# A change to a kernel

A Trainium2 kernel in raw Bass. Each change is traced through the code before it is run; then its result is given, and at the end why.

## The inputs

From the reference program:

~~~python
D_MODEL = 1024
BATCH = 1
SEQ = 256
DEPTH = 2
HEAD_DIM = 64
SB_HEADS = (3 * D_MODEL) // (8 * HEAD_DIM)
FOX_HEADS = (3 * D_MODEL) // (8 * HEAD_DIM)
SB_DIM = SB_HEADS * HEAD_DIM
FOX_DIM = FOX_HEADS * HEAD_DIM
POOL_WINDOWS = (2, 4, 8, 16)
POOL_DIM = D_MODEL // 4
POOL_GROUP = POOL_DIM // len(POOL_WINDOWS)
MIX_DIM = SB_DIM + FOX_DIM + POOL_DIM
SPLIT_POINTS = [SB_DIM, 2 * SB_DIM, 3 * SB_DIM,
                3 * SB_DIM + FOX_DIM, 3 * SB_DIM + 2 * FOX_DIM, 3 * SB_DIM + 3 * FOX_DIM,
                3 * SB_DIM + 3 * FOX_DIM + FOX_HEADS]
C_IN = 3 * SB_DIM + 3 * FOX_DIM + FOX_HEADS + POOL_DIM
Q_BLOCK = 128
MEM_LEN = 256
XA_HEADS = 4
XA_HEAD_DIM = D_MODEL // XA_HEADS
D_FF = ((8 * D_MODEL // 3 + 255) // 256) * 256
N_EXPERTS = 8
TOP_K = 2
MOE_BLOCK = 256
N_DENSE = (DEPTH + 1) // 2
N_MOE = DEPTH // 2
EPS = 1e-6
kernel_name = 'hymba_sb_fox_pool_moe_trunk'
_drawn_inputs = setup_inputs
def setup_inputs(seed: int = 0) -> dict:
    key = jax.random.key(seed)
    ks = jax.random.split(key, 26)
    f32 = jnp.float32
    def nrm(k, shape, fan_in):
        return jax.random.normal(k, shape, f32) * (fan_in ** -0.5)
    def gain(k, shape):
        return 1.0 + 0.05 * jax.random.normal(k, shape, f32)
    return {
        'x': jax.random.normal(ks[0], (BATCH, SEQ, D_MODEL), f32),
        'mem': jax.random.normal(ks[1], (BATCH, MEM_LEN, D_MODEL), f32),
        'mix_norm_pre': gain(ks[2], (DEPTH, D_MODEL)),
        'mix_norm_post': gain(ks[3], (DEPTH, D_MODEL)),
        'w_in': nrm(ks[4], (DEPTH, D_MODEL, C_IN), D_MODEL),
        'b_forget': 2.0 + 0.5 * jax.random.normal(ks[5], (DEPTH, FOX_HEADS), f32),
        'pool_w': nrm(ks[6], (DEPTH, len(POOL_WINDOWS), POOL_GROUP, POOL_GROUP), POOL_GROUP),
        'pool_scale': 1.0 + 0.1 * jax.random.normal(ks[7], (DEPTH, POOL_DIM), f32),
        'w_out': nrm(ks[8], (DEPTH, MIX_DIM, D_MODEL), MIX_DIM),
        'xa_norm_pre': gain(ks[9], (DEPTH, D_MODEL)),
        'xa_norm_post': gain(ks[10], (DEPTH, D_MODEL)),
        'mem_norm': gain(ks[11], (DEPTH, D_MODEL)),
        'xa_wq': nrm(ks[12], (DEPTH, D_MODEL, D_MODEL), D_MODEL),
        'xa_wkv': nrm(ks[13], (DEPTH, D_MODEL, 2 * D_MODEL), D_MODEL),
        'xa_wo': nrm(ks[14], (DEPTH, D_MODEL, D_MODEL), D_MODEL),
        'ffn_norm_pre': gain(ks[15], (DEPTH, D_MODEL)),
        'ffn_norm_post': gain(ks[16], (DEPTH, D_MODEL)),
        'dense_w_gate': nrm(ks[17], (N_DENSE, D_MODEL, D_FF), D_MODEL),
        'dense_w_up': nrm(ks[18], (N_DENSE, D_MODEL, D_FF), D_MODEL),
        'dense_w_down': nrm(ks[19], (N_DENSE, D_FF, D_MODEL), D_FF),
        'router_w': nrm(ks[20], (N_MOE, D_MODEL, N_EXPERTS), D_MODEL),
        'moe_w_gate': nrm(ks[21], (N_MOE, N_EXPERTS, D_MODEL, D_FF), D_MODEL),
        'moe_w_up': nrm(ks[22], (N_MOE, N_EXPERTS, D_MODEL, D_FF), D_MODEL),
        'moe_w_down': nrm(ks[23], (N_MOE, N_EXPERTS, D_FF, D_MODEL), D_FF),
    }
def setup_inputs(seed=0):
    import zlib
    import numpy as np
    out = dict(_drawn_inputs(seed))
    spreads = {}
    factors = {}
    for name, (base, spread) in spreads.items():
        noise = np.random.default_rng([zlib.crc32(name.encode()), seed]).standard_normal(out[name].shape)
        drawn = base * np.exp(spread * noise) if base else spread * noise
        out[name] = __import__('jax').numpy.asarray(drawn.astype(out[name].dtype))
    for name, factor in factors.items():
        out[name] = (out[name] * factor).astype(out[name].dtype)
    return out
~~~

## The kernel

This version passes the check below. Parts that the changes do not touch are left out, as marked.

~~~python
from contextlib import ExitStack, nullcontext
import numpy as np
import concourse.bass as bass
from concourse import mybir
ALU = mybir.AluOpType
ACT = mybir.ActivationFunctionType
AX_X = mybir.AxisListType.X
F32 = mybir.dt.float32
F32R = mybir.dt.float32r
I32 = mybir.dt.int32
U32 = mybir.dt.uint32
P = 128
D = 1024
SEQ = 256
DEPTH = 2
KT = D // P
TT = SEQ // P
HD = 64
HEADS = 6
# ... lines 20 to 38 left out
PIECE = KT * FFC
PIECE_DMAS = 1
NORMS = 7
# ... lines 42 to 44 left out
QUARTER = P // 4
# ... lines 46 to 49 left out
GROUPS = 4
UNITS = ((1, 0, 6), (0, 0, 3), (3, 0, 6), (0, 3, 6), (2, 0, 6), (6, 0, 6), (5, 0, 3), (4, 0, 6), (5, 3, 6), (7, 0, 6))
COUNT_UNITS = len(UNITS)
STEPS_BEFORE = [sum(stop - start for _, start, stop in UNITS[:u]) for u in range(COUNT_UNITS + 1)]
STRAIGHT_OF = (3, 1, 1, 0, 0, 3, 1, 0)
STRAIGHT = {u: STRAIGHT_OF[expert] for u, (expert, _, _) in enumerate(UNITS)}
WIDE_SLOTS = {3: P + P // 4, 4: SEQ}
MOST = {0: QUARTER, 1: HALF_BLOCK, 2: P, **WIDE_SLOTS}
# ... lines 58 to 60 left out
ROW_PAIRS = KT // 2
FIRST_BY_ACT, FIRST_BY_DVE = (0, 2), (1, 3)
STAGES = [("mixT", 4), ("u", 2), ("f", 1), ("fqk", 6), ("sqk", 6), ("pool", 2), ("v", 4), ("out", 4),
          ("memT", 4), ("xk", 8), ("xv", 4), ("xaT", 4), ("xq", 8), ("xo", 4), ("ffT", 4)]
WIDE_BLOCKS = {"v": 1, "out": 2, "xv": 2, "xo": 2}
COUNT = dict(STAGES)
TURNED_BEFORE = {("out", 2): "memT", ("xv", 2): "xaT"}
ORDER = [(name, i) for name, count in STAGES if name not in TURNED_BEFORE.values() for i in range(count)]
for _before, _name in TURNED_BEFORE.items():
    _at = ORDER.index(_before)
    ORDER[_at:_at] = [(_name, i) for i in range(COUNT[_name])]
SPLIT_STAGES = ("mixT", "pool", "memT", "xaT", "ffT")
MIXED_IN_ORDER = [k for k in range(KT) if k % PAIRS < PAIRS - 1 or k >= 2 * PAIRS] + [PAIRS - 1, 2 * PAIRS - 1]
PIECE_STAGES = ("u", "fqk", "sqk", "v", "out", "xk", "xv", "xq", "xo")
def is_wide(name, i):
    return i // 2 < WIDE_BLOCKS.get(name, 0)
# ... lines 77 to 97 stand in the diff
    return numbers
BANK_OF = bank_numbers()
BEFORE_IN_BANK = [max((m for m in range(n) if BANK_OF[m] == BANK_OF[n]), default=None) for n in range(len(BANK_OF))]
C_IDENT, C_EPS, C_FIRST = 0, 128, 132
# ... lines 102 to 105 left out
G_MIX, G_XA, G_MEM, G_FF, G_POOL, G_ROWS = 0, 16, 32, 48, 64, 68
GAIN_OF = {"mixT": G_MIX, "xaT": G_XA, "memT": G_MEM, "ffT": G_FF}
C_MOE = (DEPTH - 1) * (PIECES + MIXER) + PIECES
TOTAL = C_MOE + MIXER * EXPERTS
def of_step(s):
    return 2 if s < WIDE_STEPS - 1 else 1
def in_stream():
    order = []
    for u, (_, start, stop) in enumerate(UNITS):
        for s in range(start, stop):
            for kind in ("gate", "up"):
                order += [(u, kind, s, i) for i in range(of_step(s))]
            if s > start:
                order += [(u, "down", s - 1, i) for i in range(of_step(s - 1))]
        order += [(u, "down", stop - 1, i) for i in range(of_step(stop - 1))]
    return order
# ... lines 122 to 125 left out
def piece(u, kind, s, i=0):
# ... lines 127 to 140 left out
def rows_at(u, s, where):
    _, start, stop = UNITS[u]
# ... lines 143 to 149 left out
def lay_out(given):
    pieces = np.zeros((TOTAL, P, PIECE), np.float32)
# ... lines 152 to 154 left out
    for layer in range(DEPTH):
# ... lines 156 to 163 left out
        for p, (stage, i, half) in enumerate(PIECE_TILES):
# ... lines 165 to 175 left out
    for u, (e, start, stop) in enumerate(UNITS):
        for s in range(start, stop):
            n = of_step(s)
            at = slice(s * WIDE, s * WIDE + n * FFC)
            for i in range(n):
                rows = slice(i * (D // n), (i + 1) * (D // n))
# ... lines 182 to 209 left out
def build(nc, a, out, consts_dram):
    with ExitStack() as ctx:
        def sb(name, shape, dt=F32):
            return ctx.enter_context(nc.sbuf_tensor(name, shape, dt))
        def sem(name):
            return ctx.enter_context(nc.semaphore(name))
        banks = ctx.enter_context(nc.psum_tensor("banks", [P, BANKS, HALF], F32))
        with ExitStack() as as_low:
            raw_low = as_low.enter_context(nc.sbuf_tensor("raw_low", [P, RAW, PIECE], F32R))
        raw = sb("raw", [P, RAW, PIECE])
        res = sb("res", [P, TT, D])
        cst = sb("cst", [P, C_KEPT])
        gcols = sb("gcols", [P, G_ROWS])
        stats = sb("stats", [P, 3, 2 * NORMS * DEPTH])
# ... lines 224 to 226 left out
        with ExitStack() as before_experts:
            w_high = before_experts.enter_context(nc.sbuf_tensor("w_high", [P, SPLIT, PIECE], F32R))
            w_low = before_experts.enter_context(nc.sbuf_tensor("w_low", [P, SPLIT, PIECE], F32R))
            rows = before_experts.enter_context(nc.sbuf_tensor("rows", [P, 2, 2 * KT * SEQ], F32R))
# ... lines 231 to 236 stand in the diff
            w_forget = before_experts.enter_context(nc.sbuf_tensor("w_forget", [P, DEPTH, KT, HEADS], F32))
            zeros = before_experts.enter_context(nc.sbuf_tensor("zeros", [P, D], F32))
        hT_high, hT_low = hT[:, 0:FPS, :], hT[:, FPS:2 * FPS, :]
        f_high, f_low = (hT[:, i, 0:KT * HEADS].rearrange("p (k h) -> p k h", k=KT) for i in range(2))
        with ExitStack() as as_low:
            added_low = as_low.enter_context(nc.sbuf_tensor("added_low", [P, ADDED, PIECE], F32R))
        added = sb("added", [P, ADDED, PIECE])
        with ExitStack() as as_parts:
            turned_parts = as_parts.enter_context(nc.sbuf_tensor("turned_parts", [P, 2, GROUPS, P], F32R))
        turned = sb("turned", [P, GROUPS, SEQ])
        slot_rows = sb("slot_rows", [P, 2, D])
# ... lines 248 to 250 left out
        with ExitStack() as in_dense:
            hT_end = in_dense.enter_context(nc.sbuf_tensor("hT_end", [P, 2 * FPS, SEQ], F32R))
        inner_odd = sb("inner_odd", [P, WIDE])
        with ExitStack() as as_parts:
            share_parts = as_parts.enter_context(nc.sbuf_tensor("share_parts", [P, 4096], F32R))
        after_heads = sb("after_heads", [P, 4096])
        with ExitStack() as as_low:
            rows_low = as_low.enter_context(nc.sbuf_tensor("rows_low", [P, 2, KT, SEQ], F32R))
        token_rows = sb("token_rows", [P, 2, KT, SEQ])
        rows_high = sb("rows_high", [P, KT, P], F32R)
# ... lines 261 to 266 stand in the diff
        neg_ones = early[:, C_NEG - C_KEPT:C_NEG + P - C_KEPT]
        ones = early[:, C_ONES - C_KEPT:C_ONES + SEQ - C_KEPT]
        strict = early[:, C_STRICT - C_KEPT:C_STRICT + TRI - C_KEPT]
# ... lines 270 to 277 left out
        def view(t, at, *dims):
            n = int(np.prod(dims))
            flat = t[:, at:at + n]
            if len(dims) == 1:
                return flat
            if len(dims) == 2:
                return flat.rearrange("p (a b) -> p a b", a=dims[0])
            return flat.rearrange("p (a b c) -> p a b c", a=dims[0], b=dims[1])
        def plain(t):
            return t.bitcast(F32)
        (x_high, x_low), (mix_high, mix_low) = (
            [view(rows[:, i, :], j * KT * SEQ, KT, SEQ) for j in range(2)] for i in range(2))
        x_high_f, x_low_f = plain(x_high), plain(x_low)
        qkT = view(phase, 0, 12, SEQ)
        vals = view(phase, 3072, TT, 2 * MIX)
        fox_p = view(phase, 4608, 2, TRI)
        fox_pT = view(phase, 5376, 2, TRI)
        sb_l = view(phase, 6144, 2, TRI)
        sb_keep = view(phase, 6912, 2, TRI)
        sb_w = view(phase, 7680, 2, TRI)
        forget = view(phase, 8448, 3, SEQ)
        mem_n = view(phase, 0, TT, D)
        xkT = view(phase, 0, KT, SEQ)
        xval = view(phase, 2048, TT, D)
# ... lines 302 to 307 stand in the diff
        inner = [inner_wide[:, 0, :], inner_odd[:, :]]
        inner_rest = [inner_wide[:, 1, i * P:(i + 1) * P] for i in range(2)]
        turned_rest = inner_wide[:, 1, 2 * P:3 * P]
        y_high = view(share_parts, 0, 2, D)
        place_rows = view(after_heads, 3072, TT, SEQ)
        spread = view(share_parts, 3584, 2, SEQ)
        gpre = after_heads[:, 0:D]
        xn_high = rows_low[:, 1, :, :].rearrange("p k s -> p (k s)").rearrange("p (t d) -> p t d", t=TT)
        xn_low = view(share_parts, D, TT, D)
        xT = view(after_heads, D, KT, SEQ)
        router_wide = view(after_heads, 3072, KT, QUARTER)
# ... lines 319 to 324 left out
        gpost = phase[:, 8192:9216]
        flat_xn = xn[:, :, :].rearrange("p t d -> p (t d)")
        fox_q = view(flat_xn, 0, HEADS, SEQ)
        fox_k = view(phase, 0, HEADS, SEQ)
# ... lines 329 to 340 left out
        bias_f = view(small, 28, DEPTH)
# ... lines 342 to 353 left out
        router = view(small, 208, KT, 8)
# ... lines 355 to 359 left out
        up_to_quarter = view(small, 80, 8)
        gate_slot = view(small, 204, 2)
        consts_in = sem("consts_in")
# ... lines 363 to 368 stand in the diff
        gpost_in = sem("gpost_in")
        raw_in = [sem(f"raw_in{s}") for s in range(RAW + ADDED)]
        h_kept, h_back = sem("h_kept"), sem("h_back")
# ... lines 372 to 376 left out
        tile_full = sem("tile_full")
# ... lines 378 to 380 left out
        tile_dve = sem("tile_dve")
# ... lines 382 to 394 left out
        fox_scored, fox_masked, fox_exp, fox_prob, fox_turned, fox_pt, fox_out, fox_high, fox_mix = (
            sem(f"fox_{n}") for n in ("scored", "masked", "exp", "prob", "turned", "pt", "out", "high", "mix"))
        sb_scored, sb_soft, sb_kept, sb_summed, sb_logw, sb_wt, sb_out, sb_high, sb_mix = (
            sem(f"sb_{n}") for n in ("scored", "soft", "kept", "summed", "logw", "wt", "out", "high", "mix"))
        xa_scored, xa_max, xa_exp, xa_prob, xa_turned, xa_pt, xa_out, xa_high, xa_mix = (
            sem(f"xa_{n}") for n in ("scored", "max", "exp", "prob", "turned", "pt", "out", "high", "mix"))
# ... lines 401 to 409 left out
        rest_silu, rest_hidden, rest_turned, rest_ready = (
            sem(f"rest_{n}") for n in ("silu", "hidden", "turned", "ready"))
# ... lines 412 to 427 left out
        more_turned, more_ready = sem("more_turned"), sem("more_ready")
        spread_full, spread_ready = sem("spread_full"), sem("spread_ready")
        sum_full, sum_added = sem("sum_full"), sem("sum_added")
# ... lines 431 to 437 stand in the diff
            for who, moved in enumerate((tile_act, tile_dve)):
                count = MOVER[:n].count(who)
# ... lines 440 to 446 stand in the diff
        def before_mixer(layer):
            return PIECES * (layer + 1)
        def wait_used(eng, layer, c, r):
# ... lines 450 to 455 left out
            if p < PIECES:
                stage, i, half = PIECE_TILES[p]
                if half:
                    eng.wait_ge(tile_full, tile(layer, stage, i + 1) + 1)
# ... lines 460 to 463 left out
        def halves_before(layer, p):
            first = [half == 0 for _, _, half in PIECE_TILES]
            return layer * sum(first) + sum(first[:p])
        def weights(at, *dims):
            return view(w_high[:, at, :], 0, *dims), view(w_low[:, at, :], 0, *dims)
        def parts_before(layer, stage):
            return (2 * COUNT["out"] + 2 * TT) * layer + (*NORMED, "y").index(stage) * COUNT["out"]
        def norm(layer, j):
            return NORMS * layer + (j + 1 if j else 0)
        def split_tile(layer, stage, i):
            src = banks[:, BANK_OF[tile(layer, stage, i)], :]
            if stage == "pool":
                g, d = G_POOL + 2 * layer + i, 2 * PAIRS + i
                return [(mix_high[:, d, :], src[:, 0:SEQ], gcols[:, g:g + 1], mix_low[:, d, :])]
            parts = []
            for j in range(2):
                d = 2 * i + j
# ... lines 481 to 486 stand in the diff
            src = banks[:, n_bank, 0:SEQ]
            if stage == "f":
                return move(forget[0:HEADS, 0, :], src[0:HEADS, :])
            if stage == "u":
                return move(u_pad[:, i, PAD:], src)
            if stage == "fqk":
                for h in (2 * (i % PAIRS), 2 * (i % PAIRS) + 1):
                    ins = move((fox_q if i < PAIRS else fox_k)[own_rows(h), h, :], src[own_rows(h), :],
                               HD ** -0.5 if i < PAIRS else 1.0)
                return ins
            if stage == "sqk":
                return move(qkT[:, 2 * PAIRS + i, :], src, HD ** -0.5 if i < PAIRS else 1.0)
            if stage == "xk":
                return move(xkT[:, i, :], src)
            if stage == "xq":
                return move(xqT[:, i, :], src, XHD ** -0.5)
            if stage == "ffT":
                pair = slice(2 * i, 2 * i + 2)
                return move(xT[:, pair, :].rearrange("p a b -> p (a b)"), banks[:, BANK_OF[tile(layer, stage, i)], :])
            dst = {"v": vals, "xv": xval}[stage]
# ... lines 507 to 509 left out
            return move(dst[:, i % 2, first:first + FFC], src)
# ... lines 511 to 638 left out
        def _(sp):
            for t in range(TT):
                sp.dma_start(h_res[:, t, :], a["x"][0, t * P:(t + 1) * P, :]).then_inc(x_in[t], 16)
            sp.dma_start(cst[:, 0:C_FIRST], consts_dram[:, 0:C_FIRST]).then_inc(ident_in, 16)
            def load_gpost(layer, q):
                if q == 0:
                    sp.wait_ge(sb_mix, PAIRS * (layer + 1))
                    sp.wait_ge(fox_mix, PAIRS * (layer + 1))
                else:
                    sp.wait_ge(h_ready, TT * (3 * layer + q))
                name = ("mix_norm_post", "xa_norm_post", "ffn_norm_post")[q]
                dst = gpost if (layer, q) != (DEPTH - 1, 2) else gpost_last
                sp.dma_start(dst, a[name][layer:layer + 1, :].to_broadcast([P, D])).then_inc(gpost_in, 16)
            def load(c, r=0, n=None):
                k = c - c_moe
                if k == 0:
                    sp.wait_ge(tile_full, after(DEPTH - 1, "xv"))
                if k == 8:
                    sp.wait_ge(tile_full, tile(DEPTH - 1, "xo", 1) + 1)
                if k == 10:
                    sp.wait_ge(first_half, halves_before(DEPTH - 1, last_pieces[1]) + 1)
                if k == 12:
                    sp.wait_ge(tile_full, after(DEPTH - 1, "xo"))
                if k == 16:
                    sp.wait_ge(h_kept, TT * 16)
                    sp.wait_ge(row_high, TT)
                if k >= len(ring):
                    wait_mixed(sp, c - len(ring))
                elif 2 <= k < 2 + RAW:
                    sp.wait_ge(low_ready, c - 2 - RAW + 1)
                elif RAW <= c < c_moe:
                    sp.wait_ge(low_ready, r * RAW + (c - RAW + 1))
                src = a["pieces"][bass.ds(n + c, 1), :, :].rearrange("o p n -> p (o n)") if n is not None else a["pieces"][c]
                sp.dma_start(raw_at(c), src).then_inc(raw_in[slot(c)], 16)
            def mixer(c):
                load(c)
                load(c + 1)
                with sp.Fori(0, (STEPS - 1) // 2) as n:
# ... lines 677 to 679 left out
            for layer in range(DEPTH):
                for p in range(PIECES):
                    if (layer, p) == (0, SPLIT):
                        sp.dma_start(cst[:, C_FIRST:C_KEPT], consts_dram[:, C_FIRST:C_KEPT]).then_inc(consts_in, 16)
# ... lines 684 to 690 stand in the diff
                c = first_piece(layer) + PIECES
                if layer == 0:
                    mixer(c)
                else:
                    for c in range(C_MOE, TOTAL):
                        load(c)
                if layer == DEPTH - 1:
                    wait_mixed(sp, TOTAL + 1 - len(ring))
                load_gpost(layer, 2)
            sp.wait_ge(h_kept, TT * 16)
            for t in range(TT):
                sp.dma_start(h_last[:, t, :], kept[t * P:(t + 1) * P, :]).then_inc(h_back, 16)
            sp.wait_ge(out_done, TT * 16)
        @block.gpsimd
        def _(pool):
# ... lines 706 to 722 left out
            for layer in range(DEPTH):
                wait_moved(pool, after(layer, "mixT"))
# ... lines 725 to 735 left out
                wait_moved(pool, after(layer, "u"))
                for c in range(2):
                    u = u_pad[:, c, :]
                    end = PAD + SEQ
                    def wider(dst, src, shift):
                        lo = 2 * shift - 1
                        chain(pool.tensor_tensor(dst[:, lo:end], src[:, lo:end], src[:, lo - shift:end - shift], ALU.add))
# ... lines 743 to 747 left out
                    for half, src in enumerate((run_a, run_b)):
                        rows = slice(64 * half, 64 * half + 64)
                        chain(pool.tensor_tensor(pool_r[rows, c, :], src[rows, PAD:end], inv_count[rows, c, :], ALU.mult))
                        ins = pool.tensor_tensor(pool_r[rows, c, :], pool_r[rows, c, :], u[rows, PAD:end], ALU.subtract)
                        chain(ins)
                pool.engine_nop().then_inc(pool_ready, 1)
# ... lines 754 to 759 stand in the diff
            pool.wait_ge(router_ready, 1)
            chain(pool.memset(router_wide, 0.0))
            for k in range(KT):
# ... lines 763 to 780 left out
            def load_rows(u):
                n = UNITS[u][0]
                for block in range(ROW_LOADS[u]):
                    count = (MOST[STRAIGHT[u]] if STRAIGHT[u] < 3 else P) if block == 0 else QUARTER
                    first_row = n * SEQ + block * P
                    pool.dma_start(slot_rows[0:count, block, :], by_slot[first_row:first_row + count, :]).then_inc(rows_in, 16)
# ... lines 787 to 806 left out
            pool.wait_ge(gpost_in, 16 * 3 * DEPTH)
# ... lines 808 to 810 left out
        def _(act):
# ... lines 812 to 816 left out
            def move(out_, in_, scale=1.0):
                return act.activation(out_, in_, ACT.Copy, scale=scale)
# ... lines 819 to 832 left out
            def rms_part(n, t, block, blocks, src):
# ... lines 834 to 840 left out
                if block < blocks - 1:
                    chain(act.activation(part_bias[:, t, block:block + 1], sums, ACT.Identity, bias=bias, scale=1.0 / D))
# ... lines 843 to 852 left out
            def take(layer, stage, i):
                n = tile(layer, stage, i)
                if splits(layer, stage):
                    act.wait_ge(tile_full, n + 1)
                    for dst, src, gain, _ in split_tile(layer, stage, i):
                        ins = move(dst, src, gain)
                    ins.then_inc(tile_high, 1)
                elif stage in NORMED:
                    act.wait_ge(tile_full, n + 1)
                    rms_part(norm(layer, 2 * NORMED.index(stage) + 1), i % 2, i // 2, 2, banks[:, BANK_OF[n], :])
                elif MOVER[n] == 0:
# ... lines 864 to 872 stand in the diff
                rms(n, 0, h_res)
                act.wait_ge(h_ready, made + TT)
                sums = stats[:, 0, 2 * n + 1:2 * n + 2]
# ... lines 876 to 878 left out
                for t in range(TT):
                    act.dma_start(kept[t * P:(t + 1) * P, :], h_res[:, t, :]).then_inc(h_kept, 16)
            def take_all(layer, stage, start=0, stop=BANKS, last_split=True):
# ... lines 882 to 890 stand in the diff
                        split_behind(layer, stage, i - 1)
            def split_behind(layer, stage, i=None, half=1):
                i = COUNT[stage] - 2 if i is None else i
                p = PIECE_TILES.index((stage, i, half)) + SPLIT
                if p < PIECES or layer < DEPTH - 1:
# ... lines 896 to 993 left out
            def take_rows(u, i, bank):
                act.wait_ge(gathered, TURNS_BEFORE[u] + i + 1)
                block, count, k0, k1 = row_turn(u, i)
                move(token_rows[:, u % 2, k0:k1, block * P:block * P + count],
                     view(banks[:, bank, :], 0, k1 - k0, count)).then_inc(x_ready, 1)
# ... lines 999 to 1011 left out
            def expert(e, groups):
# ... lines 1013 to 1033 left out
                def next_rows(s, where):
                    what = rows_at(e, s, where)
# ... lines 1036 to 1039 left out
                def take_output():
                    act.wait_ge(spread_ready, e + 1)
                    wait_mixed(act, piece(e, "down", last, of_step(last) - 1))
                    for high, _, src, of_slot in output_parts(e, groups):
                        move(high, src, of_slot).then_inc(y_high_ready, 1)
                def take_rest_output():
                    act.wait_ge(spread_ready, e + 1)
                    act.wait_ge(rest_done, piece(e, "down", last, of_step(last) - 1) - c_moe + 1)
                    high, _, src, of_slot = output_block(e, 1)
                    move(high, src, of_slot).then_inc(rest_high_ready, 1)
# ... lines 1050 to 1133 left out
            act.dma_start(gcols[:, :], a["gains"]).then_inc(vectors_in, 16)
            for layer in range(DEPTH):
# ... lines 1136 to 1151 left out
                wait_moved(act, after(layer, "f"))
# ... lines 1153 to 1167 left out
                heads(layer)
                split_behind(layer, "v")
                take_all(layer, "out")
                take_all(layer, "xk", 0, 2)
# ... lines 1172 to 1177 stand in the diff
                cross_front(layer, 1)
                split_behind(layer, "xq", 4)
                take_all(layer, "xq", 6, last_split=False)
                xa_heads(layer)
                split_behind(layer, "xq")
                take_all(layer, "xo", last_split=False)
                if layer < DEPTH - 1:
# ... lines 1185 to 1210 left out
            for t in range(TT):
                act.wait_ge(h_ready, TT * (3 * DEPTH - 1) + t + 1)
# ... lines 1213 to 1217 left out
        def _(dve):
# ... lines 1219 to 1236 left out
            def move(out_, in_, scale=1.0):
                return dve.tensor_scalar(out_, in_, scale, None, ALU.mult)
            def low(out_, in_, high, gain=None):
                if gain is None:
                    return dve.tensor_tensor(out_, in_, plain(high), ALU.subtract)
                return dve.scalar_tensor_tensor(out=out_, in0=in_, scalar=gain, in1=plain(high), op0=ALU.mult,
                                                op1=ALU.subtract)
            def split(layer, c, r=0):
                dve.wait_ge(high_ready, r * RAW + (c + 1))
                low(low_at(c), raw_at(c), high_at(c)).then_inc(low_ready, 1)
            def take(layer, stage, i):
                n = tile(layer, stage, i)
                if splits(layer, stage):
                    dve.wait_ge(tile_high, highs_before(n) + 1)
                    for high, src, gain, dst in split_tile(layer, stage, i):
                        ins = low(dst, src, high, gain)
                    ins.then_inc(tile_dve, 1)
                elif stage in NORMED:
                    q, t, at = NORMED.index(stage), i % 2, slice(i // 2 * HALF, (i // 2 + 1) * HALF)
# ... lines 1256 to 1258 left out
                    give_gain(res[:, t, at], banks[:, BANK_OF[n], :], at).then_inc(tile_dve, 1)
                    if i >= COUNT[stage] - TT:
                        dve.wait_ge(tile_dve, MOVER[:n + 1].count(1))
                        add_to_rows(t, res[:, t, :], inv_rms(norm(layer, 2 * q + 1), t))
                elif MOVER[n] == 1:
                    dve.wait_ge(tile_full, n + 1)
                    plain_tile(move, layer, stage, i).then_inc(tile_dve, 1)
# ... lines 1266 to 1278 stand in the diff
                        split_behind(layer, stage, i - 1)
            def split_behind(layer, stage, i=None, half=1):
                i = COUNT[stage] - 2 if i is None else i
                p = PIECE_TILES.index((stage, i, half)) + SPLIT
                if p < PIECES or layer < DEPTH - 1:
                    split(layer, first_piece(layer) + p)
            def decay(layer):
                fl, fa, fc = (forget[0:HEADS, r, :] for r in range(3))
                wait_moved(dve, after(layer, "f"))
# ... lines 1288 to 1318 left out
            def heads(layer):
                for i in range(1, HEADS + 2):
# ... lines 1321 to 1329 left out
                    if i >= 2 and i % 2 == 1:
                        pair = (i - 3) // 2
                        dve.wait_ge(sb_high, PAIRS * layer + pair + 1)
                        low(mix_low[:, pair, :], head_bank(layer, 7)[:, 0:SEQ], mix_high[:, pair, :]).then_inc(sb_mix, 1)
# ... lines 1334 to 1365 left out
            def take_hidden(n, last=False):
                dve.wait_ge(hT_half, n + 1)
                high, dst = hT_last if last else (hT_high, hT_low)
                low(dst, hidden, high).then_inc(hT_ready, 1)
# ... lines 1370 to 1421 left out
            def expert(e, groups):
# ... lines 1423 to 1436 left out
                def take_turned(s):
# ... lines 1438 to 1441 left out
                    elif groups == 1:
                        parts = halves_at(e, s)
# ... lines 1444 to 1455 left out
                def take_output():
                    for j, (high, rest, src, of_slot) in enumerate(output_parts(e, groups)):
                        dve.wait_ge(y_high_ready, 2 * e + j + 1)
                        low(rest, src, high, of_slot).then_inc(y_low_ready, 1)
                def take_rest_output():
                    dve.wait_ge(rest_high_ready, e + 1)
                    high, rest, src, of_slot = output_block(e, 1)
                    low(rest, src, high, of_slot).then_inc(rest_low_ready, 1)
# ... lines 1464 to 1475 left out
                def take_rest_turned():
                    dve.wait_ge(turned_high, step_of(e, last) + 1)
                    low(turned_parts[:, 1, 2:4, :], turned_of(last)[:, 2:4, :], turned_parts[:, 0, 2:4, :]).then_inc(hT_ready, 1)
# ... lines 1479 to 1487 left out
                def make_low(c, half):
# ... lines 1489 to 1491 left out
                    low(low_half(c, half), raw_half(c, half), high_half(c, half)).then_inc(half_low, 1)
                def split_expert():
                    dve.wait_ge(rows_high_ready, e + 1)
                    low(rows_low[:, e % 2, :, 0:P], token_rows[:, e % 2, :, 0:P], rows_high[:, :, :]).then_inc(rows_low_ready, 1)
# ... lines 1496 to 1554 left out
            def low_rows(pair):
                at = slice(pair * SEQ, (pair + 1) * SEQ)
                dve.wait_ge(row_high, TT)
                low(xn_low[:, :, at], xn[:, :, at], xn_high[:, :, at]).then_inc(row_low, 1)
# ... lines 1559 to 1629 left out
            for layer in range(DEPTH):
# ... lines 1631 to 1638 left out
                low(f_low, w_forget[:, layer, :, :], f_high).then_inc(forget_low, 1)
# ... lines 1640 to 1648 left out
                if layer == 0:
                    for k in range(KT):
                        g = G_FF + KT * (DEPTH - 1) + k
                        ins = dve.tensor_scalar(router[:, k, :], router[:, k, :], gcols[:, g:g + 1], None, ALU.mult)
# ... lines 1653 to 1661 left out
                heads(layer)
                split_behind(layer, "v")
                take_all(layer, "out")
                take_all(layer, "xk", 0, 2)
# ... lines 1666 to 1671 stand in the diff
                cross_front(layer, 1)
                split_behind(layer, "xq", 4)
                take_all(layer, "xq", 6, last_split=False)
                xa_heads(layer)
                split_behind(layer, "xq")
                take_all(layer, "xo", last_split=False)
                if layer < DEPTH - 1:
# ... lines 1679 to 1688 left out
                else:
# ... lines 1690 to 1693 left out
                    dve.wait_ge(gpost_in, 16 * 3 * DEPTH)
# ... lines 1695 to 1697 left out
                    give_gain(gained_rows[1], res[:, 1, :], slice(0, D), gpost_last).then_inc(gained, 1)
# ... lines 1699 to 1706 left out
        def _(pe):
            def bank(n):
                m = BEFORE_IN_BANK[n]
                if m is not None:
                    pe.wait_ge((tile_act, tile_dve)[MOVER[m]], MOVER[:m + 1].count(MOVER[m]))
                return banks[:, BANK_OF[n], :]
            def wait_turned(layer, stage, k):
                if k % 2 == 0:
                    pe.wait_ge(tile_dve, MOVER[:tile(layer, stage, k // 2) + 1].count(1))
# ... lines 1716 to 1719 left out
            def parts(pair, *at):
# ... lines 1721 to 1727 left out
            def turn_stage(layer, stage, src, ready, count, fill=0):
                for t in range(TT):
                    pe.wait_ge(ready, count - TT + t + 1)
                    for i in range(COUNT[stage]):
                        n = tile(layer, stage, i)
                        dst = banks[:, BANK_OF[n], :] if t else bank(n)
                        for j in range(2):
                            ins = pe.transpose(dst[:, j * SEQ + t * P:j * SEQ + (t + 1) * P],
                                               src[:, t, (2 * i + j) * P:(2 * i + j + 1) * P], ident)
                        if t == TT - 1:
                            ins.then_inc(tile_full, 1)
                    if fill and t == 0:
                        keep_busy(banks[:, BANK_OF[tile(layer, stage)], P:2 * P], fill)
            def wide_block(layer, stage, i, tokens):
                per = KT // 2
                in_order = MIXED_IN_ORDER if stage == "out" else list(range(KT))
                for half in range(2):
                    c = first_piece(layer) + PIECE_TILES.index((stage, i, half))
# ... lines 1746 to 1748 left out
                    for t in range(TT):
                        n = tile(layer, stage, i + t)
                        dst = banks[:, BANK_OF[n], :] if half else bank(n)
                        for j, k in enumerate(in_order[half * per:(half + 1) * per]):
# ... lines 1753 to 1756 left out
                            ins = product(dst, parts(tokens, every, k, slice(t * P, (t + 1) * P)), parts(wt, every, j, every),
                                          half == 0 and j == 0, half == 1 and j == per - 1)
                        if half:
# ... lines 1760 to 1766 stand in the diff
            def pieces(layer, stage, tokens=None, x=x_parts, turned=None, of=None):
                for i in range(COUNT[stage]) if of is None else of:
                    if is_wide(stage, i):
                        if i % 2 == 0:
                            wide_block(layer, stage, i, tokens)
                        continue
                    n = tile(layer, stage, i)
                    if i % 2 == 0:
                        c = first_piece(layer) + PIECE_TILES.index((stage, i, 1))
                        pe.wait_ge(high_ready, c + 1)
                        pe.wait_ge(low_ready, c + 1)
                        wt = weights(c % SPLIT, KT, FFC)
                    dst = bank(n)[:, 0:FFC]
                    cols = slice((i % 2) * P, (i % 2 + 1) * P)
                    for k in range(KT):
                        if turned is not None and i == 0:
                            wait_turned(layer, turned, k)
                        if tokens is None:
                            stay, move = parts(wt, every, k, cols), parts(x, every, k, every)
                        else:
                            stay, move = parts(tokens, every, k, cols), parts(wt, every, k, every)
                        ins = product(dst, stay, move, k == 0, k == KT - 1)
                    ins.then_inc(tile_full, 1)
            def head_front(layer, i):
                rows, c, n = own_rows(i), i // 2, HEADS * layer + i
# ... lines 1792 to 1803 left out
            def heads(layer):
                for i in range(1, HEADS + 2):
# ... lines 1806 to 1829 left out
                    if i == 1:
                        wait_moved(pe, after(layer, "v"))
# ... lines 1832 to 1854 left out
            def xa_heads(layer):
                for i in range(1, XH + 2):
                    if i == 2:
                        wait_moved(pe, after(layer, "xq"))
# ... lines 1859 to 1886 left out
            def gate_or_up(c, at, half, turned=None, before=None):
# ... lines 1888 to 1891 left out
                for j in range(FPS):
                    dst, cols = banks[:, 4 + 2 * half + j, :], slice(j * P, (j + 1) * P)
                    for k in range(KT):
                        if turned is not None and j == 0:
                            wait_turned(turned, "ffT", k)
# ... lines 1897 to 1919 left out
            def turn_rows(u, i, bank):
                block, count, k0, k1 = row_turn(u, i)
# ... lines 1922 to 1970 left out
            def expert(e, groups):
# ... lines 1972 to 1983 left out
                def columns(half, s):
                    kind, dst = ("gate", "up")[half], banks[:, 4 + half, :]
# ... lines 1986 to 2010 left out
                def rest_columns(half, s):
                    kind, per = ("gate", "up")[half], KT // of_step(s)
# ... lines 2013 to 2026 left out
                def split_columns(which, s):
                    kind, dst = ("gate", "up")[which], banks[:, 4 + which, 0:width(s)]
# ... lines 2029 to 2149 left out
                def wait_rows_taken():
# ... lines 2151 to 2153 left out
                    elif what is not None:
                        pe.wait_ge(x_ready, TURNS_BEFORE[e + 1] + what + 1)
                def next_rows(s, where):
                    what = rows_at(e, s, where)
# ... lines 2158 to 2266 left out
            pe.nop().then_inc(tile_full, 1)
            keep_busy(banks[:, 0, :], AT_START)
            for layer in range(DEPTH):
# ... lines 2270 to 2274 left out
                pieces(layer, "u", turned="mixT")
                dst = bank(tile(layer, "f"))
                pe.wait_ge(forget_low, layer + 1)
                for k in range(KT):
                    ins = product(dst[0:HEADS, 0:SEQ], parts((f_high, f_low), every, k, every), parts(x_parts, every, k, every),
                                  k == 0, k == KT - 1)
                ins.then_inc(tile_full, 1)
                pieces(layer, "fqk")
                pieces(layer, "sqk")
# ... lines 2284 to 2287 left out
                for c in range(COUNT["pool"]):
                    pe.matmul(bank(tile(layer, "pool", c))[:, 0:SEQ], poolw[:, layer, c, :], pool_r[:, c, :],
                              start=True, stop=True).then_inc(tile_full, 1)
                pieces(layer, "v", x_parts, of=range(2))
                wait_moved(pe, tile(layer, "v", 0))
                pe.wait_ge(decay_ready, layer + 1)
                head_front(layer, 0)
                head_front(layer, 1)
# ... lines 2296 to 2302 stand in the diff
                wait_moved(pe, tile(layer, "xq", 4))
                cross_front(layer, 0)
                cross_front(layer, 1)
                pieces(layer, "xq", x=mix_parts, of=range(6, COUNT["xq"]))
                xa_heads(layer)
                pieces(layer, "xo", mix_parts)
                if layer < DEPTH - 1:
# ... lines 2310 to 2314 left out
                if layer == 0:
                    gate_or_up(c, 0, 0, turned=0)
# ... lines 2317 to 2327 left out
                pe.wait_ge(tile_dve, MOVER[:tile(layer, "ffT", 2) + 1].count(1))
                for n, k in enumerate((0, 1, 4, 5, 2, 3, 6, 7)):
                    if n == 4:
                        wait_moved(pe, after(layer, "ffT"))
# ... lines 2332 to 2378 left out
~~~

## The check

Each version is built for the chip and then run in the instruction-level simulator with its race detector on. The run must end, and the outputs must be finite and agree with the reference within bounds. A version can fail by a data race, a semaphore race, a deadlock, NaN or inf, wrong values, a read of memory that it has not written, or a refusal by the build. The simulator fills memory that was never written with NaN and refuses most reads of bytes that still belong to an earlier tile.

## Change 1, to the kernel above

~~~diff
--- before.py
+++ after.py
@@ -77,21 +77,21 @@
 PIECE_TILES = [(name, i, half) for name in PIECE_STAGES for i in range(0, COUNT[name], 2)
                for half in ((0, 1) if is_wide(name, i) else (1,))]
 assert len(PIECE_TILES) == PIECES
-PER_LAYER = len(ORDER)
+ORDERS = [[what for what in ORDER if layer == 0 or what[0] != "memT"] for layer in range(DEPTH)]
 NORMED = ("out", "xo")
 def splits(layer, name):
     return name in SPLIT_STAGES and (layer, name) != (DEPTH - 1, "ffT")
 def movers():
     who = [0]
     for layer in range(DEPTH):
-        who += [1 if splits(layer, name) or name in NORMED else (i + 1) % 2 for name, i in ORDER]
+        who += [1 if splits(layer, name) or name in NORMED else (i + 1) % 2 for name, i in ORDERS[layer]]
     return who
 MOVER = movers()
 BANKS_PASSED = {("v", 0): 2, ("memT", 0): 4, ("xq", 0): 4, ("ffT", 0): 4}
 def bank_numbers():
     numbers, at = [0], 1
-    for _ in range(DEPTH):
-        for what in ORDER:
+    for order in ORDERS:
+        for what in order:
             at += BANKS_PASSED.get(what, 0)
             numbers.append(at % BANKS)
             at += 1
@@ -231,6 +231,8 @@
             h_res = before_experts.enter_context(nc.sbuf_tensor("h_res", [P, TT, D], F32))
             hT = before_experts.enter_context(nc.sbuf_tensor("hT", [P, 2 * FPS, SEQ], F32R))
             xn = before_experts.enter_context(nc.sbuf_tensor("xn", [P, TT, D], F32))
+            with ExitStack() as as_parts:
+                phase_parts = as_parts.enter_context(nc.sbuf_tensor("phase_parts", [P, 9 * D], F32R))
             phase = before_experts.enter_context(nc.sbuf_tensor("phase", [P, 9 * D], F32))
             early = before_experts.enter_context(nc.sbuf_tensor("early", [P, C_END - C_KEPT], F32))
             poolw = before_experts.enter_context(nc.sbuf_tensor("poolw", [P, DEPTH, 2, P], F32))
@@ -261,6 +263,7 @@
         piece_high = sb("piece_high", [P, HALVES, HALF_PIECE], F32R)
         more_rows = piece_high[:, 0:2, :].bitcast(F32)
         kept = nc.dram_tensor("kept", (SEQ, D), F32, kind="Internal").ap()
+        memory_parts = nc.dram_tensor("memory_parts", (P, 2 * KT * SEQ), F32, kind="Internal").ap()
         by_slot = nc.dram_tensor("by_slot", (EXPERTS * SEQ, D), F32, kind="Internal").ap()
         ident = cst[:, C_IDENT:C_IDENT + P]
         neg_tri = early[:, C_TRI - C_KEPT:C_TRI + P - C_KEPT]
@@ -302,6 +305,7 @@
         xqT = view(phase, 4096, KT, SEQ)
         x_p = view(phase, 6144, 2, TT * SEQ)
         x_pT = view(phase, 7168, 2, TT * SEQ)
+        next_memory = [view(phase_parts, 4096 + j * KT * SEQ, KT, SEQ) for j in range(2)]
         silu_g = view(phase, 2048, 2, FFC)
         hidden = view(phase, 1536, 2, FFC)
         inner_wide = view(after_heads, 2048, 2, WIDE)
@@ -363,6 +367,8 @@
         ident_in = sem("ident_in")
         x_in = [sem(f"x_in{t}") for t in range(TT)]
         mem_in = sem("mem_in")
+        next_high, next_low = sem("next_high"), sem("next_low")
+        parts_kept, parts_back = sem("parts_kept"), sem("parts_back")
         vectors_in = sem("vectors_in")
         forget_in = sem("forget_in")
         small_in = sem("small_in")
@@ -431,7 +437,7 @@
         first_gained = sem("first_gained")
         out_done = sem("out_done")
         def tile(layer, stage, i=0):
-            return 1 + PER_LAYER * layer + ORDER.index((stage, i))
+            return 1 + sum(len(order) for order in ORDERS[:layer]) + ORDERS[layer].index((stage, i))
         def after(layer, stage):
             return tile(layer, stage, COUNT[stage] - 1) + 1
         def wait_moved(eng, n):
@@ -440,7 +446,7 @@
                 if count:
                     eng.wait_ge(moved, count)
         def highs_before(n):
-            names = [None] + DEPTH * [name for name, _ in ORDER]
+            names = [None] + [name for order in ORDERS for name, _ in order]
             return sum(name in SPLIT_STAGES for name in names[:n])
         def first_piece(layer):
             return layer * (PIECES + MIXER)
@@ -481,6 +487,14 @@
                 g = GAIN_OF[stage] + KT * layer + d
                 high, low = (mix_high, mix_low) if stage == "xaT" else (x_high, x_low)
                 parts.append((high[:, d, :], src[:, j * SEQ:(j + 1) * SEQ], gcols[:, g:g + 1], low[:, d, :]))
+            return parts
+        def next_memory_tile(i):
+            src = banks[:, BANK_OF[tile(0, "memT", i)], :]
+            parts = []
+            for j in range(2):
+                d = 2 * i + j
+                g = G_MEM + KT + d
+                parts.append((next_memory[0][:, d, :], src[:, j * SEQ:(j + 1) * SEQ], gcols[:, g:g + 1], next_memory[1][:, d, :]))
             return parts
         def plain_tile(move, layer, stage, i):
             n_bank = BANK_OF[tile(layer, stage, i)]
@@ -684,7 +698,12 @@
                         sp.dma_start(early[:, :], consts_dram[:, C_KEPT:C_END]).then_inc(consts_in, 16)
                     if p == 14:
                         load_gpost(layer, 0)
-                        sp.dma_start(mem_n[:, :, :], a["mem"][0].rearrange("(t p) d -> p t d", p=P)).then_inc(mem_in, 16)
+                        if layer == 0:
+                            sp.dma_start(mem_n[:, :, :], a["mem"][0].rearrange("(t p) d -> p t d", p=P)).then_inc(mem_in, 16)
+                        else:
+                            sp.wait_ge(parts_kept, 16)
+                            sp.wait_ge(tile_full, after(layer, "v"))
+                            sp.dma_start(plain(rows[:, 0, :]), memory_parts).then_inc(parts_back, 16)
                     if p == 26:
                         load_gpost(layer, 1)
                     load(first_piece(layer) + p)
@@ -754,6 +773,8 @@
                 if layer == 0:
                     for b in range(EXPERTS * TT):
                         pool.dma_start(by_slot[b * P:(b + 1) * P, :], zeros[:, :]).then_inc(zeroed, 16)
+                    pool.wait_ge(next_low, COUNT["memT"])
+                    pool.dma_start(memory_parts, phase[:, 4096:4096 + 2 * KT * SEQ]).then_inc(parts_kept, 16)
             last = DEPTH - 1
             pool.wait_ge(xa_mix, XH * DEPTH)
             pool.dma_start(gpre, a["ffn_norm_pre"][last:last + 1, :].to_broadcast([P, D])).then_inc(gpre_in, 16)
@@ -864,9 +885,15 @@
                     act.wait_ge(tile_full, n + 1)
                     plain_tile(move, layer, stage, i).then_inc(tile_act, 1)
             def memory(layer):
-                act.wait_ge(mem_in, 16 * (layer + 1))
+                act.wait_ge(mem_in, 16)
                 for t in range(TT):
                     rms(norm(layer, 0) + 1, t, mem_n)
+            def next_parts():
+                for i in range(COUNT["memT"]):
+                    act.wait_ge(tile_dve, MOVER[:tile(0, "memT", i) + 1].count(1))
+                    for dst, src, gain, _ in next_memory_tile(i):
+                        ins = move(dst, src, gain)
+                    ins.then_inc(next_high, 1)
             def route_front(layer):
                 n, made = norm(layer, 4), TT * (3 * layer + 1)
                 act.wait_ge(h_ready, made + 1)
@@ -882,9 +909,11 @@
                 for i in range(start, min(stop, COUNT[stage])):
                     if is_wide(stage, i) and i % 2 == 0:
                         split_behind(layer, stage, i, 0)
-                    if (stage, i) in TURNED_BEFORE:
+                    if (stage, i) == ("xv", 2) or (layer, stage, i) == (0, "out", 2):
                         take_all(layer, TURNED_BEFORE[stage, i])
-                    if (stage, i) == ("out", 0):
+                    if (layer, stage, i) == (0, "out", 2):
+                        next_parts()
+                    if (layer, stage, i) == (0, "out", 0):
                         memory(layer)
                     take(layer, stage, i)
                     if stage in PIECE_STAGES and i % 2 == 1 and (i < COUNT[stage] - 1 or last_split):
@@ -1172,6 +1201,8 @@
                 pre(layer, 1)
                 take_all(layer, "xk", 2)
                 take_all(layer, "xv")
+                if layer == 0:
+                    act.wait_ge(parts_kept, 16)
                 take_all(layer, "xq", 0, 5)
                 take(layer, "xq", 5)
                 cross_front(layer, 0)
@@ -1266,13 +1297,21 @@
             def memory(layer):
                 for t in range(TT):
                     normed(norm(layer, 0) + 1, t, mem_n, mem_n).then_inc(mem_ready, 1)
+            def next_parts():
+                for i in range(COUNT["memT"]):
+                    dve.wait_ge(next_high, i + 1)
+                    for high, src, gain, dst in next_memory_tile(i):
+                        ins = low(dst, src, high, gain)
+                    ins.then_inc(next_low, 1)
             def take_all(layer, stage, start=0, stop=BANKS, last_split=True):
                 for i in range(start, min(stop, COUNT[stage])):
                     if is_wide(stage, i) and i % 2 == 0:
                         split_behind(layer, stage, i, 0)
-                    if (stage, i) in TURNED_BEFORE:
+                    if (stage, i) == ("xv", 2) or (layer, stage, i) == (0, "out", 2):
                         take_all(layer, TURNED_BEFORE[stage, i])
-                    if (stage, i) == ("out", 0):
+                    if (layer, stage, i) == (0, "out", 2):
+                        next_parts()
+                    if (layer, stage, i) == (0, "out", 0):
                         memory(layer)
                     take(layer, stage, i)
                     if stage in PIECE_STAGES and i % 2 == 1 and (i < COUNT[stage] - 1 or last_split):
@@ -1666,6 +1705,8 @@
                 pre(layer, 1)
                 take_all(layer, "xk", 2)
                 take_all(layer, "xv")
+                if layer == 0:
+                    dve.wait_ge(parts_kept, 16)
                 take_all(layer, "xq", 0, 5)
                 take(layer, "xq", 5)
                 cross_front(layer, 0)
@@ -1760,7 +1801,7 @@
                             ins.then_inc(tile_full, 1)
                     if half == 0:
                         ins.then_inc(first_half, 1)
-                        if (stage, i) == ("out", 2):
+                        if (layer, stage, i) == (0, "out", 2):
                             turn_stage(layer, "memT", mem_n, mem_ready, TT * (layer + 1))
                         if (stage, i) == ("xv", 2):
                             turn_stage(layer, "xaT", xn, xn_ready, TT * (3 * layer + 2))
@@ -2296,7 +2337,13 @@
                 pieces(layer, "v", x_parts, of=range(2, COUNT["v"]))
                 heads(layer)
                 pieces(layer, "out", mix_parts)
-                pieces(layer, "xk", turned="memT")
+                if layer == 0:
+                    pieces(layer, "xk", turned="memT", of=range(2))
+                    pe.wait_ge(next_low, COUNT["memT"])
+                else:
+                    pe.wait_ge(parts_back, 16)
+                    pieces(layer, "xk", of=range(2))
+                pieces(layer, "xk", of=range(2, COUNT["xk"]))
                 pieces(layer, "xv", x_parts)
                 wait_moved(pe, after(layer, "xaT"))
                 pieces(layer, "xq", x=mix_parts, of=range(6))
~~~

### Trace

1. The diff, hunk by hunk.
 - `ORDERS` drops `memT` from layer 1. `MOVER` and `bank_numbers` follow it.
 - `phase_parts`: an F32R alias of `phase`, [P, 9*D].
 - `memory_parts`: DRAM, P x 4096.
 - `next_memory`: two views at phase columns 4096 and 6144.
 - Four semaphores: `next_high`, `next_low`, `parts_kept`, `parts_back`.
 - `tile` and `highs_before` use `ORDERS`. `next_memory_tile` uses gains at `G_MEM + KT + d`.
 - SP at p 14: layer 0 loads `mem_n`, layer 1 reloads `rows[:, 0, :]`.
 - Pool stores phase 4096:8192 to DRAM in layer 0.
 - ACT and DVE: `next_parts`, layer-0-only `memory`, and a `parts_kept` wait before `xq`.
 - PE: layer-0-only `memT` turn. `xk` is split at tile 2 with new waits.

2. Tile numbers and banks. Layer 0 runs `at` from 1: mixT 1-4, u 5-6, f 7, fqk 8-13, sqk 14-19, pool 20-21, v 24-27, out0-1 28-29, memT 34-37 (banks 2,3,4,5), out2-3 38-39 (6,7), xk 40-47 (0..7), xv0-1 48-49, xaT 50-53, xv2-3 54-55, xq 60-67, xo 68-71, ffT 76-79. Layer 1 starts at 80. Does dropping `memT` shift its later banks, which hand-numbered head banks may rely on? Four passed plus four used is 8, exactly one turn modulo 8. out2 becomes 109 instead of 117, bank 5 in both. All banks are unchanged.

3. Predecessors in layer 1. xk0 is 111 (bank 7, before it v0 at 103), xk1 bank 0 after v1, xk2 bank 1 after v2, xk3 bank 2 after v3, xk4 bank 3 after out0, xk5 bank 4 after out1. The old waits of xk2-xk5 were on `memT` tiles. Head banks used in between are read on the way to `mix_high` and `mix_low`, which every `out` product consumes before xk begins. How DVE's `out` take is ordered after ACT's `rms_part` stands in left-out lines 1256 to 1258. The count now waited on is that take's own `tile_dve`, which also guarded the reuse of banks 3 and 4 by `memT`.

4. Semaphore counts. `tile_full` rises once per tile and layer 1 issues four fewer, as `tile(1, ...)` now counts. `tile_dve` follows `MOVER`; `tile_high` follows `highs_before`, which uses the same lists. A layer-1 lookup of `memT` would raise ValueError; every printed one is gone: `turn_stage` is guarded by `(0, "out", 2)`, the `take_all` of `memT` likewise, and `xk` is called with `turned="memT"` only in layer 0. `xaT` at `("xv", 2)` stays in both layers.

5. PSUM in `next_parts`. ACT waits `tile_dve` through memT i, so DVE's first read of that bank is over; ACT then reads and increments `next_high`; DVE waits `next_high >= i + 1`. Trip 0 is bank 2, trip 1 bank 3, trip 3 bank 5. While DVE reads bank i, ACT may read only bank i+1, so no pair meets in one bank. Can PE overwrite a memT bank first? `bank(n)` waits only for the first DVE take, so it does not protect the second reading. xk0 and xk1 use banks 0 and 1, and the second half of out2/out3 uses 6 and 7. xk2 would be bank 2, and `pe.wait_ge(next_low, COUNT["memT"])` stands just before it, at 4.

6. SBUF written by `next_parts`. High takes phase 4096..6144, low 6144..8192. Earlier contents: the tail of `vals`, `fox_p`, `fox_pT`, `sb_l`, `sb_keep`, `sb_w`. Could a head still be reading? PE turns `memT` inside `wide_block`, after `heads(layer)`; the Trainium skill's tensor-engine page says matmuls start and complete in program order. The memT `tile_full` therefore follows every PE head read, and the engine work on these buffers feeds PE. `gpost` begins at 8192, `xkT` and `xval` end at 4096, and `mem_n` ends at 2048: no overlap.

7. Store and reuse. Pool waits `next_low >= 4`; DVE had waited for ACT's `next_high`, so both halves are complete. The DMA reads `phase[:, 4096:8192]`, the bytes of both views. It reads them under the name `phase` although `phase_parts` wrote them. The two have equal size, and the first is freed just before the second is allocated, as with `share_parts` and `after_heads`, so the bytes coincide and are written. `xqT` would overwrite 4096 on; both writers wait `parts_kept >= 16` before `xq`. `x_p` and `x_pT` come later still.

8. Reload. The DMA fills `rows[:, 0, :]`: 4096 columns, `x_high` then `x_low`, matching the stored order. SP waits `parts_kept` and `tile_full >= after(1, "v")`, and `load_gpost` has already waited all head mixes. v is the last printed reader of `x_parts` before `xk`. PE waits `parts_back >= 16`. Then xk and xv read, and the expert loads reusing this space wait on `tile_full` after xv.

9. Legality. Both DMA ends are F32, so the HWDGE copy is no cast; the skill's DMA page allows casts only on GpSimd. The bits were rounded when ACT and DVE wrote F32R. Could the build object that an F32R matmul operand was last written by an F32 DMA? No printed line shows such a check, and the Trainium skill does not say. This stays a residual risk.

10. Deadlock. PE before xk2 needs `next_parts`, which needs only the memT tiles, already issued. ACT and DVE at `xq` need Pool's store. The printed Pool waits before it concern u tiles and `next_low`. In layer 1, SP's new wait on v comes behind the stronger head-mix waits, and p 14 is the first xk piece (u 1, fqk 3, sqk 3, v 3, out 4 make 14). No cycle.

11. Values. The same `mem` is normed without gain in both layers; the layer gain comes from `gcols` column 32 + 8 + d, within 32..47. The layer-1 `rms` and `mem_in` waits disappear with their only printed users. `mem_ready` reaches TT, which the layer-0 turn asks for.

12. Weighing. No fault follows from the printed lines. The riskiest access is the second reading of the memT banks while PE goes on to xk; `pe.wait_ge(next_low, COUNT["memT"])` before xk2 closes it. What remains is a possible build objection to the F32 reload, or a left-out reference to layer-1 `memT`. The forecast is that the version passes.

Verdict before the run: it passes the check (chance of passing: 74 in 100).

### Result

The version read memory that it had not written, or went out of bounds.

~~~text
RuntimeError: Attempt to read data for sbuf tensor phase (id: 22) accessed memory that's potentially conflicting with
  - phase_parts (line 235, 
~~~

## Trying a fix

The message says that a read through `phase` (id 22) met bytes possibly in conflict with `phase_parts`; line 235 is where that tensor is allocated, and the text is cut after it. `next_parts` writes both `next_memory` views, columns 4096 to 8192 of `phase_parts`. Pool then waits for `next_low` at 4 and stores `phase[:, 4096:4096 + 2 * KT * SEQ]`, the same 4096 columns under the other name. Step 7 noticed the two names but took equal addresses as enough; the simulator refuses most reads of bytes that belong to another tensor. The added Pool DMA sets it off. Its source has to name the writer, viewed as F32 to match `memory_parts`. Changing the writers to `phase` without a bitcast to F32R would lose the F32R outputs. The printed reload already goes through `plain(rows[:, 0, :])`, the name that its readers use.

~~~diff
--- before.py
+++ after.py
@@ -775,5 +775,5 @@
                         pool.dma_start(by_slot[b * P:(b + 1) * P, :], zeros[:, :]).then_inc(zeroed, 16)
                     pool.wait_ge(next_low, COUNT["memT"])
-                    pool.dma_start(memory_parts, phase[:, 4096:4096 + 2 * KT * SEQ]).then_inc(parts_kept, 16)
+                    pool.dma_start(memory_parts, plain(phase_parts[:, 4096:4096 + 2 * KT * SEQ])).then_inc(parts_kept, 16)
             last = DEPTH - 1
             pool.wait_ge(xa_mix, XH * DEPTH)
~~~

The store now reads the 4096 columns through the tensor that wrote them, with unchanged bytes, dtype, size and semaphore count. Later uses of this range through `phase`, beginning with `xqT`, write before they read and wait for `parts_kept`. No space or wait is added. The remaining risk is a fault beyond the store that the early stop hid, such as the reload into `rows` or a left-out reader of the overlaid head buffers; neither is visible, so passing is likely. Chance of passing: 82 in 100.

The patched version deadlocked.

~~~text
DeadlockException: Deadlock detected!
simulate(): machine quiescent with 16 timeline(s) still parked — deadlock:
  Core 0: DVE waits for ACT, ACT waits for DVE.
  The program has branches, so an instruction said to be still to come may never run.
  Core 0: DVE is stuck at I-6221 (TensorScalarPtr, kernel.py:1266): rms_ready (Sem143) is 18 and must be >= 19. ACT I-1896 (
~~~

### A second try, on top of the first

The ownership fault is gone; a deadlock that it hid now shows, set off by the change itself. DVE, at line 1266, waits for `rms_ready` at 19 and finds 18; the text is cut inside ACT's entry. That wait likely lies in a left-out DVE helper and likely asks for `TT * n + t + 1`. `norm` gives layer 0 numbers 0 to 6, hence 14 increments, and layer 1 number 7, making 16. Number 8 was layer 1's `memory`, which `(layer, stage, i) == (0, "out", 0)` now skips on both engines. The `out` norm is still number 9: ACT brings the count to 18, while 2 * 9 + 1 asks for 19. `norm` must number only norms that run. Mending it there serves all its callers, where padding `rms_ready` would rest on a name whose definition is not printed.

~~~diff
--- before.py
+++ after.py
@@ -476,5 +476,5 @@
             return (2 * COUNT["out"] + 2 * TT) * layer + (*NORMED, "y").index(stage) * COUNT["out"]
         def norm(layer, j):
-            return NORMS * layer + (j + 1 if j else 0)
+            return (NORMS - 1) * layer + (layer > 0) + (j + (layer == 0) if j else 0)
         def split_tile(layer, stage, i):
             src = banks[:, BANK_OF[tile(layer, stage, i)], :]
~~~

Layer 0 keeps numbers 0 and 2 to 6, with `memory` at 1. Layer 1 gets 7 and then 8 to 12, so its `out` norm asks for 17 and 18, which ACT supplies. The columns of `stats` stay distinct and within 28. A left-out line could count from `NORMS` without `norm`, and later phases have not yet been simulated with this change; the exact match of 18 against 19 still makes passing likely. Chance of passing: 80 in 100.

The patched version passed the check.

The run confirms both edits together; the patched version was not run on a chip. The `norm` edit cures the deadlock and adds no wait, and it gives up no overlap and no part of the change. The store edit only satisfies the name check, since the same bytes move. The `rms_ready` formula was guessed from left-out lines, though 18 against 19 fits it. "`norm` must number only norms that run" is too strong: an extra increment of `rms_ready` could supply the count too.

## Why change 1 failed

Two rules decide the case. From the stated check: most reads are refused when their bytes still belong to another tensor, even one at the same address. Before the change, the printed lines had neither `phase_parts` nor the store that reads its bytes as `phase`.

From counting semaphores: a wait whose count is computed from a fixed numbering needs an increment for each number below it. If an event is removed, either the numbering closes up or something else supplies its increments. Before the change, `memory` ran in both layers and filled the number that `norm` left for it.

On a chip both forms of the store move the same bytes, and the waits on `next_high` and `next_low` already order it after both writers, so that form would do no harm there (not run). A wait for a count that nothing supplies would not end on a chip either.

The trace in hindsight. Step 7 went wrong. It noted that the DMA "reads them under the name `phase` although `phase_parts` wrote them", then closed the point with "the bytes coincide and are written". The likeness to `share_parts` and `after_heads` covered only how they are allocated, not whether a read crosses names. Printed code shows the safe habit: `low` reads `plain(high)`, a bitcast of the very tensor that was written. Step 7 had both names in hand; holding them against the stated check, which goes by the tensor and not by the address, would have shown the fault.

Steps 4, 10 and 11 missed the second fault. Step 4 recounted the tile semaphores but not the norms. Step 11 saw the layer-1 `rms` calls of `memory` disappear and did not ask what counts them, although `norm` with its `NORMS * layer` was printed and still left a number for them. Step 10 ended with "No cycle", but a deadlock needs no cycle in the intended order: a missing increment is enough. The wait itself stands in left-out lines, so this could be suspected, not proven.

Step 5 says that while DVE reads bank i, ACT "may read only bank i+1". ACT does not wait for `next_low`, and DVE has taken all four memT tiles before its own `next_parts`, so ACT may already be at any later memT bank. Its conclusion still holds, because DVE enters bank i only after ACT has left it.

Step 12's "No fault follows from the printed lines" is false for the Pool store. It ranked the PSUM rereading as the riskiest access; the aliased store and the removed norm should have come first. The build objection that step 9 kept as a risk did not arise.

To carry over. When a change adds a second tensor name over the same SBUF bytes, check that each read uses the name of the last writer, through a bitcast if the dtype must differ. Equal addresses and correct semaphores do not satisfy this simulator. When a change removes a repeated step, recount each numbering and each semaphore that counted it, not only the ones that the diff edits.
